# A change to a kernel

A Trainium2 kernel in Tile for eight cores. Each change is traced through the code before it is run; then its result is given, and at the end why.

## The inputs

From the reference program:

~~~python
D_MODEL = 2048
BATCH = 1
SEQ = 256
DEPTH = 1
S5_WIDTH = D_MODEL // 2
S5_GROUP = 16
S5_GROUPS = S5_WIDTH // S5_GROUP
S5_STATE = 64
LRU_WIDTH = D_MODEL // 2
LRU_BLOCKS = 16
LRU_BLOCK = LRU_WIDTH // LRU_BLOCKS
CONV_WIDTH = 4
LRU_C = 8.0
HEAD_DIM = 128
N_HEADS = 8
ATTN_WIDTH = N_HEADS * HEAD_DIM
Q_BLOCK = 128
N_BRANCH = 3
D_FF = 4 * D_MODEL
IN_COLS = S5_WIDTH + LRU_WIDTH + 3 * ATTN_WIDTH + N_BRANCH * D_MODEL
EPS = 1e-6
kernel_name = "hybrid_s5_rglru_stickbreak_gated"
~~~

## The kernel

This version passes the check below. Parts that the changes do not touch are left out, as marked.

~~~python
import contextlib
import itertools
import math
from concourse import mybir, bass
bf = mybir.dt.bfloat16
f32 = mybir.dt.float32
i32 = mybir.dt.int32
AX = ("core_a", "core_b", "hbm")
OP = mybir.AluOpType
AF = mybir.ActivationFunctionType
MAGIC = 12582912.0
TWO_PI = 2.0 * math.pi
def input_shard_spec():
    return {
        "s5_lam_re": (None, AX, None), "s5_lam_im": (None, AX, None), "s5_log_dt": (None, AX),
        "s5_b_re": (None, AX, None, None), "s5_b_im": (None, AX, None, None),
        "s5_c_re": (None, AX, None, None), "s5_c_im": (None, AX, None, None),
        "s5_d": (None, AX), "s5_w_glu": (None, None, AX), "s5_b_glu": (None, AX),
        "lru_conv_w": (None, None, AX), "lru_conv_b": (None, AX),
        "lru_w_r": (None, AX, None, None), "lru_b_r": (None, AX, None),
        "lru_w_i": (None, AX, None, None), "lru_b_i": (None, AX, None), "lru_lambda": (None, AX),
        "w_br_s5": (None, None, AX), "w_br_lru": (None, None, AX), "w_br_attn": (None, None, AX),
# ... lines 23 to 25 left out
def kernel(tc, ins, outs):
    nc = tc.nc
    out = outs[0]
    with contextlib.ExitStack() as st:
# ... lines 30 to 37 left out
        def G(shape, dt, name):
            return pool.tile(shape, dt, name=name)
        def P(shape, dt, name, bufs=1):
            return prep.tile(shape, dt, name=name, bufs=bufs)
        def T(shape, dt, name, bufs=1):
            return (late or early).tile(shape, dt, name=name, bufs=bufs)
        BANKS = {"a": 3, "b": 2, "c": 3}
        ring = itertools.cycle("acacacbb")
        def ps(shape, dt=f32, tag=None):
            tag = tag or next(ring)
            return pp.tile(shape, dt, name="ps" + tag, tag="ps" + tag, bufs=BANKS[tag])
        def W(shape, name, offset):
            return wpool.tile(shape, bf, name=name, offset=offset)
        st.enter_context(tc.manual_schedule(engines={mybir.EngineType.PE, mybir.EngineType.Pool, mybir.EngineType.SP}))
        ge_all = G([128, 8, 256], bf, "ge_all")
        y_all = [G([128, 8, 256], bf, f"y_all{b}") for b in range(3)]
        m_all = [G([128, 8, 2, 128], bf, f"m_all{h}") for h in range(2)]
        hg_all = [G([128, 8, 2, 128], bf, f"hg_all{h}") for h in range(2)]
        shared = [ge_all, *y_all, *m_all, *hg_all]
        V = nc.vector
        ident = G([128, 128], bf, "ident")
        nc.gpsimd.memset(ident[:], 1.0)
        nc.gpsimd.affine_select(out=ident[:], in_=ident[:], pattern=[[-1, 128]], compare_op=OP.is_equal, fill=0.0, base=0, channel_multiplier=1)
        ti = T([128, 64], i32, "ti")
        nc.gpsimd.iota(ti[:], pattern=[[1, 64]], base=0, channel_multiplier=0)
        tf = T([128, 64], f32, "tf")
        nc.vector.tensor_copy(out=tf[:], in_=ti[:])
        mC = T([128, 2], f32, "mC")
        mi = T([128, 2], i32, "mi")
        nc.gpsimd.iota(mi[:], pattern=[[16, 2]], base=0, channel_multiplier=1)
        V.tensor_scalar(out=mi[:], in0=mi[:], scalar1=16, scalar2=None, op0=OP.bitwise_and)
        V.tensor_scalar(out=mC[:], in0=mi[:], scalar1=0, scalar2=None, op0=OP.is_equal)
        mB = T([128, 2], f32, "mB")
        nc.gpsimd.memset(mB[:], 1.0)
        nc.gpsimd.affine_select(out=mB[:], in_=mB[:], pattern=[[-64, 2]], compare_op=OP.is_ge, fill=0.0, base=0, channel_multiplier=1)
        nc.gpsimd.affine_select(out=mB[:], in_=mB[:], pattern=[[64, 2]], compare_op=OP.is_ge, fill=0.0, base=63, channel_multiplier=-1)
        m4 = T([128, 4], f32, "m4")
        nc.gpsimd.memset(m4[:], 1.0)
# ... lines 76 to 85 left out
        SYNC = mybir.DependencyInfo(mybir.DependencyClass.Sync, mybir.DependencyReason.DATA)
        hist = []
        def load(dst, src, us, paced=True, hold=None):
            d = nc.sync.dma_start(out=dst, in_=src)
            if hold is not None:
                tc.add_manual_dep(d.ins, hold.ins.name, SYNC, reason="after the exchange is sent")
            if paced:
                acc = 0.0
                for i in range(len(hist) - 1, -1, -1):
                    if acc >= 2.4:
                        tc.add_manual_dep(d.ins, hist[i][0].ins.name, SYNC, reason="bounded DMA queue")
                        break
                    acc += hist[i][1]
            hist.append((d, us))
        x2 = ins["x"][0].rearrange("(h p) n -> p h n", p=128)
        xt = P([128, 2, 2048], bf, "xt")
# ... lines 102 to 106 left out
        wn = [W([128, 16, 128], f"wn{i}", 4096 * i) for i in range(5)]
        wg = [W([128, 16, 256], f"wg{i}", 20480 + 8192 * i) for i in range(3)]
        def load_n(i, parts=1, paced=True):
            n = 16 // parts
            for q in range(parts):
                load(wn[i][:, n * q:n * q + n], w_in[:, n * q:n * q + n, bass.ds(pid * 128 + 1024 * i, 128)], 2.92 / parts, paced)
        load_n(0, 2, False)
        RA = T([25, 128], bf, "RA")
        RB = T([17, 128], bf, "RB")
# ... lines 116 to 133 left out
        for i in (2, 1, 0):
            if i == 1:
                load(wglu[:], ins["s5_w_glu"][0].rearrange("(j p) n -> p j n", p=128), 1.46)
            for q in range(2):
                load(wg[i][:, 8 * q:8 * q + 8], w_in[:, 8 * q:8 * q + 8, bass.ds(pid * 256 + 5120 + 2048 * i, 256)], 1.6)
        wbr = [G([128, 8, 256], bf, f"wbr{i}") for i in range(3)]
        for i, n in ((2, "w_br_attn"), (1, "w_br_lru"), (0, "w_br_s5")):
            load(wbr[i][:], ins[n][0].rearrange("(j p) n -> p j n", p=128), 1.6)
        xo = G([128, 2, 256], bf, "xo")
        load(xo[:], x2[:, :, bass.ds(pid * 256, 256)], 0.4)
        wout = G([128, 16, 256], bf, "wout")
        wo = ins["w_out"][0].rearrange("(j p) n -> p j n", p=128)
        for q in range(2):
            load(wout[:, 8 * q:8 * q + 8], wo[:, 8 * q:8 * q + 8], 1.6)
        wup = G([128, 16, 1024], bf, "wup")
        wu = ins["w_up"][0].rearrange("(j p) n -> p j n", p=128)
        def load_up(q, hold=None, parts=(0, 1)):
            for k in parts:
                load(wup[:, 8 * k:8 * k + 8, 256 * q:256 * q + 256], wu[:, 8 * k:8 * k + 8, 256 * q:256 * q + 256], 1.6, hold=hold if k == parts[0] else None)
        wdn = [W([128, 2, 8, 256], f"wdn{q}", (0, 8192, 20480, 28672)[q]) for q in range(4)]
        wd = ins["w_down"][0].rearrange("(r m p) n -> p r m n", p=128, m=8)
        def load_dn(q):
            for k in range(2):
                load(wdn[q][:, k], wd[:, :, 2 * q + k], 1.6)
        warm = ps([128, 128], tag="c")
        for _ in range(70):
            nc.tensor.matmul(warm[:], lhsT=ident[:], rhs=ident[:], start=True, stop=True)
        NOSYNC = mybir.DependencyInfo(mybir.DependencyClass.NoSync, mybir.DependencyReason.DATA)
        def after(inst, *prev):
            for p in prev:
                tc.add_manual_dep(inst.ins, p.ins.name, NOSYNC, reason="issue order")
            return inst
        R3 = T([4, 2, 64], bf, "R3")
        nc.vector.tensor_copy(out=R3[:], in_=ldt[:].unsqueeze(2).to_broadcast([4, 2, 64]))
        pT = ps([128, 29], bf, tag="b")
        nc.tensor.transpose(out=pT[:, 4:29], in_=RA[:], identity=ident[0:25, 0:25])
        nc.tensor.transpose(out=pT[:, 0:4], in_=R3[:].rearrange("a b c -> a (b c)"), identity=ident[0:4, 0:4])
        pc = G([128, 29], f32, "pc")
        V.tensor_copy(out=pc[:], in_=pT[:])
        g1 = lambda j: pc[:, 4 + j:5 + j]
        ss = T([128, 2, 2], f32, "ss")
        junk = P([128, 1024], bf, "junk")
        junk2 = P([128, 1024], bf, "junk2")
        sq_i = None
        for h in range(2):
            sq_i = nc.scalar.activation(out=junk[:], in_=xt[:, h, 1024:2048], func=AF.Square, scale=2048 ** -0.5, accum_out=ss[:, h, 0:1])
            V.scalar_tensor_tensor(out=junk2[:], in0=xt[:, h, 0:1024], scalar=1.0 / 2048, in1=xt[:, h, 0:1024], op0=OP.mult, op1=OP.mult, accum_out=ss[:, h, 1:2])
        ms = T([128, 2], f32, "ms")
        rstd1 = T([128, 2], f32, "rstd1")
        diag = T([128, 2, 128], bf, "diag")
        xT = G([128, 16, 256], bf, "xT")
        for h in range(2):
            V.tensor_scalar(out=ms[:, h:h + 1], in0=ss[:, h, 0:1], scalar1=ss[:, h, 1:2], scalar2=1e-6, op0=OP.add, op1=OP.add)
            pw_i = nc.gpsimd.tensor_tensor(out=rstd1[:, h:h + 1], in0=ms[:, h:h + 1], in1=neghalf[:, 0:1], op=OP.pow)
            V.tensor_scalar(out=diag[:, h], in0=ident[:], scalar1=rstd1[:, h:h + 1], scalar2=None, op0=OP.mult)
        def late_dma(out, in_):
            after(nc.gpsimd.dma_start(out=out, in_=in_), pw_i)
        late_dma(out=RB[9:10, :], in_=ins["s5_d"][:])
        late_dma(out=RB[10:14, :], in_=ins["lru_conv_w"][0])
# ... lines 193 to 202 left out
        S = lambda i: sp[:, i, :]
        dt_, zr, fr = S(0), S(1), S(2)
        after(nc.scalar.activation(out=dt_, in_=ldtc, func=AF.Exp), tbl0)
        V.tensor_tensor(out=zr, in0=lre, in1=dt_, op=OP.mult)
        pw = T([128, 3, 5, 4], f32, "pw")
        jb = tf[:, 0:5].unsqueeze(2).to_broadcast([128, 5, 4])
        V.tensor_tensor(out=pw[:, 2], in0=jb, in1=zr.unsqueeze(1).to_broadcast([128, 5, 4]), op=OP.mult)
# ... lines 210 to 213 left out
        V.scalar_tensor_tensor(out=la[:, 0:1], in0=lam, scalar=-1.0, in1=lam, op0=OP.mult, op1=OP.max)
        after(nc.scalar.activation(out=la[:, 1:2], in_=la[:, 0:1], func=AF.Exp, scale=-1.0), tbl0)
        ln_i = nc.scalar.activation(out=la[:, 2:3], in_=la[:, 1:2], func=AF.Ln, bias=1.0)
        tbl1 = after(nc.scalar.preload_act_table_set("silu_and_others"), rj_i, ln_i, sq_i)
        V.scalar_tensor_tensor(out=S(3), in0=lim, scalar=1.0 / TWO_PI, in1=dt_, op0=OP.mult, op1=OP.mult)
        V.tensor_scalar(out=S(4), in0=S(3), scalar1=MAGIC, scalar2=MAGIC, op0=OP.add, op1=OP.subtract)
        V.tensor_tensor(out=fr, in0=S(3), in1=S(4), op=OP.subtract)
        V.tensor_tensor(out=pw[:, 0], in0=jb, in1=fr.unsqueeze(1).to_broadcast([128, 5, 4]), op=OP.mult)
        V.tensor_scalar(out=pw[:, 1], in0=pw[:, 0], scalar1=0.25, scalar2=None, op0=OP.add)
        rnd0 = T([128, 2, 5, 4], f32, "rnd0")
        V.tensor_scalar(out=rnd0[:], in0=pw[:, 0:2], scalar1=MAGIC, scalar2=MAGIC, op0=OP.add, op1=OP.subtract)
        V.tensor_tensor(out=rnd0[:], in0=pw[:, 0:2], in1=rnd0[:], op=OP.subtract)
        KS = TWO_PI * (1 - 1e-7)
        tr = T([128, 2, 5, 4], f32, "tr")
        i1 = after(nc.scalar.activation(out=S(5), in_=fr, func=AF.Sin, scale=math.pi), tbl1)
        i2 = after(nc.scalar.activation(out=S(6), in_=zr, func=AF.Tanh, scale=0.5), tbl1)
        i3 = after(nc.scalar.activation(out=tr[:], in_=rnd0[:], func=AF.Sin, scale=KS), tbl1)
        lp = T([128, 2, 5, 4], f32, "lp")
        V.tensor_tensor(out=lp[:], in0=rj[:].unsqueeze(1).to_broadcast([128, 2, 5, 4]), in1=tr[:], op=OP.mult)
        lpr, lpi = lp[:, 1], lp[:, 0]
        V.tensor_tensor(out=S(13), in0=lre, in1=lre, op=OP.mult)
        V.tensor_tensor(out=S(14), in0=lim, in1=lim, op=OP.mult)
        V.tensor_tensor(out=S(13), in0=S(13), in1=S(14), op=OP.add)
        V.reciprocal(out=S(14), in_=S(13))
        V.tensor_scalar(out=S(7), in0=S(6), scalar1=-1.0, scalar2=1.0, op0=OP.mult, op1=OP.add)
        V.reciprocal(out=S(8), in_=S(7))
        V.scalar_tensor_tensor(out=S(9), in0=S(6), scalar=2.0, in1=S(8), op0=OP.mult, op1=OP.mult)
        V.scalar_tensor_tensor(out=S(10), in0=S(5), scalar=-2.0, in1=S(5), op0=OP.mult, op1=OP.mult)
        V.scalar_tensor_tensor(out=S(11), in0=S(10), scalar=1.0, in1=S(9), op0=OP.add, op1=OP.mult)
        nre, nim = S(12), lpi[:, 1]
        V.tensor_tensor(out=nre, in0=S(11), in1=S(10), op=OP.add)
        V.tensor_tensor(out=S(15), in0=nre, in1=lre, op=OP.mult)
        V.tensor_tensor(out=S(16), in0=nim, in1=lim, op=OP.mult)
        V.tensor_tensor(out=S(17), in0=nim, in1=lre, op=OP.mult)
        V.tensor_tensor(out=S(18), in0=nre, in1=lim, op=OP.mult)
        V.tensor_tensor(out=S(15), in0=S(15), in1=S(16), op=OP.add)
        V.tensor_tensor(out=S(17), in0=S(17), in1=S(18), op=OP.subtract)
        kap = T([128, 2, 4], f32, "kap")
        V.tensor_tensor(out=kap[:, 0], in0=S(15), in1=S(14), op=OP.mult)
        V.tensor_tensor(out=kap[:, 1], in0=S(17), in1=S(14), op=OP.mult)
        kl = T([128, 2, 4, 4], f32, "kl")
        klt = T([128, 2, 4, 4], f32, "klt")
        kb = lambda i: kap[:, i].unsqueeze(1).to_broadcast([128, 4, 4])
        V.tensor_tensor(out=kl[:, 0], in0=kb(0), in1=lpr[:, 0:4], op=OP.mult)
        V.tensor_tensor(out=klt[:, 0], in0=kb(1), in1=lpi[:, 0:4], op=OP.mult)
        V.tensor_tensor(out=kl[:, 1], in0=kb(0), in1=lpi[:, 0:4], op=OP.mult)
        V.tensor_tensor(out=klt[:, 1], in0=kb(1), in1=lpr[:, 0:4], op=OP.mult)
        V.tensor_tensor(out=kl[:, 0], in0=kl[:, 0], in1=klt[:, 0], op=OP.subtract)
        V.tensor_tensor(out=kl[:, 1], in0=kl[:, 1], in1=klt[:, 1], op=OP.add)
        pu = ps([128, 256], tag="c")
        def u_mm(j):
            nc.tensor.matmul(pu[:], lhsT=wn[0][:, j], rhs=xT[:, j], start=(j == 0), stop=(j == 15))
        for j in range(16):
            px = ps([128, 256], tag="a")
            for h in range(2):
                nc.tensor.matmul(px[:, 128 * h:128 * h + 128], lhsT=xt[:, h, 128 * j:128 * j + 128], rhs=diag[:, h], start=True, stop=True)
            if j % 2:
                xt_i = V.tensor_scalar(out=xT[:, j], in0=px[:], scalar1=g1(j), scalar2=None, op0=OP.mult)
            else:
                nc.scalar.activation(out=xT[:, j], in_=px[:], func=AF.Copy, scale=g1(j))
            if j > 2:
                u_mm(j - 3)
        for j in range(13, 16):
            u_mm(j)
        us = T([128, 256], bf, "us")
        nc.scalar.activation(out=us[:], in_=pu[:], func=AF.Copy)
        def proj(w, c0=0, rev=False):
            p = ps([128, 256], tag="a")
            for j in range(16):
                nc.tensor.matmul(p[:], lhsT=w[:, j, c0:c0 + 128], rhs=xT[:, j], start=(j == 0), stop=(j == 15))
            return p
        pbb = P([128, 2, 4, 4, 16], f32, "pbb")
        t4 = P([128, 2, 4, 4, 16], f32, "t4")
        bb = lambda i: Bn[:, i].unsqueeze(1).to_broadcast([128, 4, 4, 16])
        lb = lambda i: kl[:, i].unsqueeze(3).to_broadcast([128, 4, 4, 16])
        pbe = P([128, 2, 16, 2, 16], bf, "pbe")
        nc.gpsimd.tensor_tensor(out=pbb[:, 1], in0=bb(0), in1=lb(1), op=OP.mult)
        V.tensor_tensor(out=t4[:, 1], in0=bb(1), in1=lb(0), op=OP.mult)
        nc.gpsimd.tensor_tensor(out=pbb[:, 1], in0=pbb[:, 1], in1=t4[:, 1], op=OP.add)
        V.tensor_tensor(out=pbb[:, 0], in0=bb(0), in1=lb(0), op=OP.mult)
        V.tensor_tensor(out=t4[:, 0], in0=bb(1), in1=lb(1), op=OP.mult)
        V.tensor_tensor(out=pbb[:, 0], in0=pbb[:, 0], in1=t4[:, 0], op=OP.subtract)
        for i in range(2):
            src = pbb[:, i].rearrange("p j k c -> p (j k) c")
            V.tensor_scalar(out=pbe[:, i, :, 0], in0=src, scalar1=mB[:, 0:1], scalar2=None, op0=OP.mult)
            nc.scalar.activation(out=pbe[:, i, :, 1], in_=src, func=AF.Copy, scale=mB[:, 1:2])
        pbf = pbe[:].rearrange("p i (j k) g c -> p i j k (g c)", j=4)
        u4k = T([128, 4, 256], bf, "u4k")
        for k in range(4):
            V.tensor_scalar(out=u4k[:, k], in0=us[:], scalar1=m4[:, k:k + 1], scalar2=None, op0=OP.mult)
        cexp = P([128, 2, 2, 64], bf, "cexp")
        for g in range(2):
            after(V.tensor_scalar(out=cexp[:, :, g], in0=Cn[:], scalar1=mC[:, g:g + 1], scalar2=None, op0=OP.mult), xt_i)
        pct = ps([128, 2, 4, 32], tag="b")
        for i in range(2):
            nc.tensor.matmul(pct[:, i].rearrange("p a b -> p (a b)"), lhsT=cexp[:, i].rearrange("p a b -> p (a b)"), rhs=ident[:], start=True, stop=True)
        ct = P([128, 2, 4, 32], f32, "ct")
        nc.scalar.activation(out=ct[:], in_=pct[:], func=AF.Copy)
        cpad = P([128, 2, 640], bf, "cpad")
        nc.gpsimd.memset(cpad[:], 0.0)
        for i in range(2):
            nc.scalar.activation(out=cpad[:, i].rearrange("p (k s) -> p k s", s=160)[:, :, 0:32], in_=pct[:, i], func=AF.Copy, scale=(1.0, -1.0)[i])
        ph = P([128, 2, 4, 64], f32, "ph")
        rnd = P([128, 2, 4, 64], f32, "rnd")
        V.tensor_tensor(out=ph[:, 0], in0=tf[:].unsqueeze(1).to_broadcast([128, 4, 64]), in1=rnd0[:, 0, 4].unsqueeze(2).to_broadcast([128, 4, 64]), op=OP.mult)
        V.tensor_scalar(out=ph[:, 1], in0=ph[:, 0], scalar1=0.25, scalar2=None, op0=OP.add)
        V.tensor_scalar(out=rnd[:], in0=ph[:], scalar1=MAGIC, scalar2=MAGIC, op0=OP.add, op1=OP.subtract)
        V.tensor_tensor(out=rnd[:], in0=ph[:], in1=rnd[:], op=OP.subtract)
        tab = T([128, 2, 4, 64], bf, "tab")
        tab_i = after(nc.scalar.activation(out=tab[:], in_=rnd[:], func=AF.Sin, scale=KS), tbl1)
        after(nc.scalar.preload_act_table_set("gelu_apprx_tanh_and_others"), tab_i, i1, i2, i3)
        nc.vector.tensor_scalar(out=la[:, 3:4], in0=lam, scalar1=-1.0, scalar2=0.0, op0=OP.mult, op1=OP.max)
        nc.vector.tensor_scalar(out=la[:, 4:5], in0=la[:, 3:4], scalar1=la[:, 2:3], scalar2=-4.0, op0=OP.add, op1=OP.mult)
        mlru = la[:, 4:5]
        V.tensor_scalar(out=la[:, 5:6], in0=mlru, scalar1=2.0, scalar2=None, op0=OP.mult)
        mlru2 = la[:, 5:6]
        dec = T([128, 4, 2, 64], f32, "dec")
        nc.gpsimd.tensor_copy(out=dec[:].rearrange("p k i m -> p k (i m)"), in_=rj[:, 4].unsqueeze(2).to_broadcast([128, 4, 128]))
        nc.gpsimd.memset(dec[:, :, :, 0:1], 0.0)
        cab = T([128, 2, 4, 4, 32], bf, "cab")
        u4 = P([128, 2, 4, 4, 32], f32, "u4")
        cb4 = lambda i: ct[:, i].unsqueeze(1).to_broadcast([128, 4, 4, 32])
        lb4 = lambda i: lp[:, 1 - i, 1:5].unsqueeze(3).to_broadcast([128, 4, 4, 32])
        nc.gpsimd.tensor_tensor(out=u4[:, 0], in0=cb4(0), in1=lb4(0), op=OP.mult)
        nc.gpsimd.tensor_tensor(out=u4[:, 1], in0=cb4(1), in1=lb4(1), op=OP.mult)
        nc.gpsimd.tensor_tensor(out=cab[:, 0], in0=u4[:, 0], in1=u4[:, 1], op=OP.subtract)
        u5 = P([128, 2, 4, 4, 32], f32, "u5")
        nc.gpsimd.tensor_tensor(out=u5[:, 0], in0=cb4(0), in1=lb4(1), op=OP.mult)
        nc.gpsimd.tensor_tensor(out=u5[:, 1], in0=cb4(1), in1=lb4(0), op=OP.mult)
        nc.gpsimd.tensor_tensor(out=cab[:, 1], in0=u5[:, 0], in1=u5[:, 1], op=OP.add)
        cst = contextlib.ExitStack()
        cc = cst.enter_context(tc.collective(replica_groups=[list(range(8))], shared_outs=[t[:] for t in shared], sems=len(shared)))
        sems = iter(cc.sems)
        def exch(dst, src, **kw):
            sem = next(sems)
            inc = cc.remote_dma_broadcast_einops(dst, src, remote_sem=sem, **kw)
            trig = cc.last_trigger
            cc.wait_inc(sem, inc, acquire=[dst])
            return trig
        qk = T([128, 2, 256], bf, "qk")
        def qkproj(i):
            p = proj(wn[2 + i])
            if i == 0:
                nc.scalar.activation(out=qk[:, i], in_=p[:], func=AF.Copy)
            else:
                V.tensor_copy(out=qk[:, i], in_=p[:])
        qkproj(0)
        bT = T([128, 2, 4, 128], bf, "bT")
        for i in range(2):
            pb = ps([128, 4, 128], tag="b")
            for j in range(4):
                for k in range(4):
                    nc.tensor.matmul(pb[32 * k:32 * k + 32, j], lhsT=pbf[:, i, j, k], rhs=ident[:], start=True, stop=True, tile_position=(0, 32 * k))
            if i:
                V.tensor_copy(out=bT[:, i], in_=pb[:])
            else:
                nc.scalar.activation(out=bT[:, i], in_=pb[:], func=AF.Copy)
        qkproj(1)
        pT = ps([128, 17], bf, tag="c")
        nc.tensor.transpose(out=pT[:], in_=RB[:], identity=ident[0:17, 0:17])
        pd = G([128, 17], f32, "pd")
        V.tensor_copy(out=pd[:], in_=pT[:])
        hb = G([128, 12], f32, "hb")
        V.tensor_scalar(out=hb[:, 0:9], in0=pd[:, 0:9], scalar1=0.5, scalar2=None, op0=OP.mult)
        V.tensor_scalar(out=hb[:, 9:11], in0=pd[:, 15:17], scalar1=0.5, scalar2=None, op0=OP.mult)
        g2 = lambda c: pd[:, 6 + c:7 + c]
        dg = T([128, 128], bf, "dg")
        V.tensor_scalar(out=dg[:], in0=ident[:], scalar1=pd[:, 9:10], scalar2=None, op0=OP.mult)
# ... lines 382 to 392 left out
        V.tensor_tensor(out=mc[:], in0=pS[:], in1=cb, op=OP.mult)
        V.tensor_tensor(out=msn[:], in0=pS[:], in1=sb_, op=OP.mult)
        V.tensor_tensor(out=mc[:, :, 0], in0=mc[:, :, 0], in1=msn[:, :, 1], op=OP.add)
        V.tensor_tensor(out=mc[:, :, 1], in0=mc[:, :, 1], in1=msn[:, :, 0], op=OP.subtract)
        gs = T([128, 4, 2, 64], bf, "gs")
        fl = lambda t: t[:].rearrange("p a b c -> p (a b c)")
        V.tensor_tensor_scan(out=fl(gs), data0=fl(dec), data1=fl(mc), initial=0.0, op0=OP.mult, op1=OP.add)
        dc = T([128, 4, 2, 64], bf, "dc")
        ds = T([128, 4, 2, 64], bf, "ds")
        V.tensor_tensor(out=dc[:], in0=gs[:], in1=cb, op=OP.mult)
        V.tensor_tensor(out=ds[:], in0=gs[:], in1=sb_, op=OP.mult)
        V.tensor_tensor(out=dc[:, :, 0], in0=dc[:, :, 0], in1=ds[:, :, 1], op=OP.subtract)
        V.scalar_tensor_tensor(out=dc[:, :, 1], in0=dc[:, :, 1], scalar=-1.0, in1=ds[:, :, 0], op0=OP.mult, op1=OP.subtract)
# ... lines 406 to 418 left out
        py = ps([128, 4, 64], tag="b")
# ... lines 420 to 428 left out
        prs = contextlib.ExitStack()
        prep = prs.enter_context(tc.sbuf_pool(name="att", bufs=1, reuse_waits="tile"))
        ya = P([128, 256], bf, "ya")
        wts = {}
        def att_z(b):
            K = 128 * (b + 1)
# ... lines 435 to 448 left out
            wts[b] = wt
        def att_t(b):
            pt = ps([128, 2, 128], bf, tag="c")
            wT = P([128, 2, 128], bf, f"wT{b}")
            for kb in range(b + 1):
                nc.tensor.transpose(out=pt[:, kb], in_=wts[b][:, 128 * kb:128 * kb + 128], identity=ident[:])
            nc.scalar.activation(out=wT[:, :b + 1], in_=pt[:, :b + 1], func=AF.Copy)
            wts[b] = wT
        def att_o(b):
            po = ps([128, 128], tag="c")
            for kb in range(b + 1):
                nc.tensor.matmul(po[:], lhsT=vv[:, kb], rhs=wts[b][:, kb], start=(kb == 0), stop=(kb == b))
            nc.scalar.activation(out=ya[:, 128 * b:128 * b + 128], in_=po[:], func=AF.Copy)
# ... lines 462 to 466 left out
        V.tensor_scalar(out=xc[:], in0=pl[:], scalar1=cw(3), scalar2=pd[:, 14:15], op0=OP.mult, op1=OP.add)
# ... lines 468 to 470 left out
        V.scalar_tensor_tensor(out=xc[:, 3:], in0=pl[:, :253], scalar=cw(0), in1=xc[:, 3:], op0=OP.mult, op1=OP.add)
        V.tensor_copy(out=xcb[:], in_=xc[:])
        for j in range(4):
            for k in range(4):
                for i in range(2):
                    nc.tensor.matmul(py[32 * k:32 * k + 32, j, 1:64], lhsT=cab[:, i, j, k], rhs=dc[:, k, i, 0:63], start=False, stop=False, tile_position=(0, 32 * k))
        nc.tensor.matmul(py[:], lhsT=dg[:], rhs=usj, start=False, stop=True)
        ge = T([128, 256], bf, "ge")
        nc.scalar.activation(out=ge[:].rearrange("p (m j) -> p j m", j=4), in_=py[:], func=AF.Gelu_apprx_tanh)
        ge4 = T([128, 256], bf, "ge4")
        V.tensor_scalar(out=ge4[:], in0=ge[:], scalar1=0.25, scalar2=None, op0=OP.mult)
        exch(ge_all[:], ge[:], repeat="R p f -> S p R f")
        gt = G([128, 3, 2, 256], bf, "gt")
        def gate(b, c):
            p = proj(wg[b], 128 * c)
            nc.scalar.activation(out=gt[:, b, c], in_=p[:], func=AF.Tanh, scale=0.5, bias=hb[:, 2 * b + c:2 * b + c + 1])
        gate(2, 0)
        att_t(0)
        att_t(1)
        pri = ps([128, 2, 256], tag="c")
        tri = P([128, 2, 256], f32, "tri")
        for i in range(2):
            nc.tensor.matmul(pri[:, i], lhsT=wri[:, i].rearrange("p a b -> p (a b)"), rhs=xcb[:], start=True, stop=True)
            nc.scalar.activation(out=tri[:, i], in_=pri[:, i], func=AF.Tanh, scale=0.5, bias=hb[:, 9 + i:10 + i])
        tl = P([128, 256], f32, "tl")
        nc.scalar.activation(out=tl[:], in_=tri[:, 0], func=AF.Tanh, scale=mlru, bias=mlru)
        e2 = P([128, 2, 256], f32, "e2")
        nc.scalar.activation(out=e2[:, 1], in_=tri[:, 0], func=AF.Exp, scale=mlru2, bias=mlru2)
        nc.scalar.activation(out=e2[:, 0], in_=tri[:, 0], func=AF.Exp, scale=mlru, bias=mlru)
        s2l = P([128, 256], f32, "s2l")
        V.scalar_tensor_tensor(out=s2l[:], in0=e2[:, 1], scalar=1.0, in1=tl[:], op0=OP.add, op1=OP.mult)
        sq = P([128, 256], f32, "sq")
        nc.scalar.activation(out=sq[:], in_=s2l[:], func=AF.Sqrt, scale=-1.0)
        gx = P([128, 256], f32, "gx")
        V.scalar_tensor_tensor(out=gx[:], in0=tri[:, 1], scalar=1.0, in1=xc[:], op0=OP.add, op1=OP.mult)
        V.scalar_tensor_tensor(out=gx[:], in0=gx[:], scalar=0.25, in1=sq[:], op0=OP.mult, op1=OP.mult)
        yl = P([128, 256], bf, "yl")
        V.tensor_tensor_scan(out=yl[:], data0=e2[:, 0], data1=gx[:], initial=0.0, op0=OP.mult, op1=OP.add)
        gate(2, 1)
        att_o(0)
        att_o(1)
        exch(y_all[2][:], ya[:], repeat="R p f -> S p R f")
        gate(1, 0)
        exch(y_all[1][:], yl[:], repeat="R p f -> S p R f")
        pz = ps([128, 256], tag="b")
        for j in range(8):
            nc.tensor.matmul(pz[:], lhsT=wglu[:, j], rhs=ge_all[:, j], start=(j == 0), stop=(j == 7))
        tz = T([128, 256], bf, "tz")
        nc.scalar.activation(out=tz[:], in_=pz[:], func=AF.Tanh, scale=0.5, bias=hb[:, 8:9])
        ysf = T([128, 256], bf, "ysf")
        V.scalar_tensor_tensor(out=ysf[:], in0=tz[:], scalar=1.0, in1=ge4[:], op0=OP.add, op1=OP.mult)
        y0t = exch(y_all[0][:], ysf[:], repeat="R p f -> S p R f")
        gate(1, 1)
        gate(0, 0)
        gate(0, 1)
        prs.close()
        es.close()
        late = st.enter_context(tc.sbuf_pool(name="late", bufs=1, reuse_waits="tile"))
        fgb = T([128, 256], bf, "fgb")
        fgv = ins["final_norm_g"][bass.ds(pid * 256, 256)].rearrange("(a f) -> a f", a=1)
        hid_all = [[T([128, 8, 2, 128], bf, f"hid_all{m}{h}") for h in range(2)] for m in range(4)]
        sq_all = T([128, 8, 2], f32, "sq_all")
        fall = [W([128, 8, 258], f"fall{h}", 36864 + 4128 * h) for h in range(2)]
        hts = []
        hT = T([128, 2, 2, 128], bf, "hT")
        hgl = T([128, 2, 2, 128], bf, "hgl")
        load_up(0)
        load_up(1)
        load_up(2, y0t)
        trig = []
        for h in range(2):
            tsl = slice(128 * h, 128 * h + 128)
            mt = T([128, 3, 2, 128], bf, f"mt{h}")
            for b in (2, 1, 0):
                p = ps([128, 2, 128])
                for c in range(2):
                    for j in range(8):
                        nc.tensor.matmul(p[:, c], lhsT=wbr[b][:, j, 128 * c:128 * c + 128], rhs=y_all[b][:, j, tsl], start=(j == 0), stop=(j == 7))
                V.scalar_tensor_tensor(out=mt[:, b], in0=gt[:, b, :, tsl], scalar=1.0, in1=p[:], op0=OP.add, op1=OP.mult)
                if b == 1:
# ... lines 551 to 553 left out
            if h == 0:
                trig.append(mg_i)
            exch(m_all[h][:], mg[:], repeat="R p c f -> S p R c f")
        for h in range(2):
            ph2 = [ps([128, 128]) for _ in range(2)]
            for c in range(2):
                nc.tensor.matmul(ph2[c][:], lhsT=xo[:, h, 128 * c:128 * c + 128], rhs=ident[:], start=True, stop=False)
                for j in range(16):
                    nc.tensor.matmul(ph2[c][:], lhsT=wout[:, j, 128 * c:128 * c + 128], rhs=m_all[h][:, j // 2, j % 2], start=False, stop=(j == 15))
                hg_i = nc.scalar.activation(out=hgl[:, h, c], in_=ph2[c][:], func=AF.Copy, scale=g2(c))
            if h == 0:
                trig.append(hg_i)
            exch(hg_all[h][:], hgl[:, h], repeat="R p c f -> S p R c f")
            for c in range(2):
                V.tensor_copy(out=hT[:, h, c], in_=ph2[c][:])
        def h_tokens(h):
            pt = ps([128, 2, 128], bf)
            for c in range(2):
                nc.tensor.transpose(out=pt[:, c], in_=hT[:, h, c], identity=ident[:])
            ht = T([128, 256], bf, f"ht{h}")
            V.tensor_copy(out=ht[:], in_=pt[:].rearrange("p a b -> p (a b)"))
            hts.append(ht)
        load_up(3, trig[0], (0,))
        load_up(3, trig[1], (1,))
        for q in range(4):
            load_dn(q)
        nc.sync.dma_start(out=fgb[:], in_=fgv.to_broadcast([128, 256]))
        cst.close()
        shared = [*itertools.chain(*hid_all), sq_all, *fall]
        ring = itertools.cycle("ac")
        with tc.collective(replica_groups=[list(range(8))], shared_outs=[t[:] for t in shared], sems=len(shared)) as cc:
            sems = iter(cc.sems)
            junk = T([128, 256], bf, "junk")
            hid = T([128, 2, 8, 128], bf, "hid")
            sq_own = T([128, 2], f32, "sq_own")
            ri = T([128, 4], f32, "ri")
            def up(m, h):
                p = ps([128, 128])
                for j in range(16):
                    nc.tensor.matmul(p[:], lhsT=wup[:, j, 128 * m:128 * m + 128], rhs=hg_all[h][:, j // 2, j % 2], start=(j == 0), stop=(j == 15))
                rl = T([128, 128], bf, "rl", 2)
                nc.scalar.activation(out=rl[:], in_=p[:], func=AF.Relu)
                V.tensor_tensor(out=hid[:, h, m], in0=rl[:], in1=rl[:], op=OP.mult)
            def up2(q, h):
                up(2 * q, h)
                up(2 * q + 1, h)
                exch(hid_all[q][h][:], hid[:, h, 2 * q:2 * q + 2], repeat="R p c f -> S p R c f")
            po = [ps([128, 256], tag="b") for h in range(2)]
            def down(q, h):
                for i in range(2):
                    for r in range(8):
                        nc.tensor.matmul(po[h][:], lhsT=hid_all[q][h][:, r, i], rhs=wdn[q][:, i, r], start=(q + r + i == 0), stop=(q == 3 and r == 7 and i == 1))
            def finish(h):
                h2 = T([128, 256], f32, f"h2{h}")
                rf = T([128, 4], f32, f"rf{h}")
                fo = T([128, 258], bf, f"fo{h}")
                V.scalar_tensor_tensor(out=h2[:], in0=po[h][:], scalar=ri[:, 2 + h:3 + h], in1=hts[h][:], op0=OP.mult, op1=OP.add)
                nc.scalar.activation(out=junk[:], in_=h2[:], func=AF.Square, accum_out=rf[:, 3:4])
                V.tensor_tensor(out=fo[:, 0:256], in0=h2[:], in1=fgb[:], op=OP.mult)
                V.tensor_copy(out=fo[:, 256:257], in_=rf[:, 3:4])
                V.tensor_tensor(out=fo[:, 257:258], in0=rf[:, 3:4], in1=fo[:, 256:257], op=OP.subtract)
                exch(fall[h][:], fo[:], repeat="R p f -> S p R f")
                V.tensor_reduce(out=rf[:, 0:1], in_=fall[h][:, :, 256:258], axis=mybir.AxisListType.XY, op=OP.add)
                V.tensor_scalar(out=rf[:, 1:2], in0=rf[:, 0:1], scalar1=1.0 / 2048, scalar2=1e-6, op0=OP.mult, op1=OP.add)
                nc.gpsimd.tensor_tensor(out=rf[:, 2:3], in0=rf[:, 1:2], in1=neghalf[:, 0:1], op=OP.pow)
                fin = T([128, 8, 256], bf, f"fin{h}")
                ov = out[0, 128 * h:128 * h + 128, :].rearrange("p (a b) -> p a b", a=8)
                V.tensor_scalar(out=fin[:, 0:5], in0=fall[h][:, 0:5, 0:256], scalar1=rf[:, 2:3], scalar2=None, op0=OP.mult)
                nc.scalar.activation(out=fin[:, 5:8], in_=fall[h][:, 5:8, 0:256], func=AF.Copy, scale=rf[:, 2:3])
                nc.sync.dma_start(out=ov[:, 0:5], in_=fin[:, 0:5])
                nc.sync.dma_start(out=ov[:, 5:8], in_=fin[:, 5:8])
            for q, h in ((0, 0), (1, 0), (0, 1), (1, 1)):
                up2(q, h)
            for h in range(2):
                h_tokens(h)
                nc.scalar.activation(out=junk[:], in_=hts[h][:], func=AF.Square, accum_out=sq_own[:, h:h + 1])
            exch(sq_all[:], sq_own[:], repeat="R p f -> S p R f")
            for q, h in ((2, 0), (2, 1), (3, 0), (3, 1)):
                up2(q, h)
            V.tensor_reduce(out=ri[:, 0:2], in_=sq_all[:].rearrange("p r h -> p h r"), axis=mybir.AxisListType.X, op=OP.add)
            V.tensor_scalar(out=ri[:, 0:2], in0=ri[:, 0:2], scalar1=1.0 / 2048, scalar2=1e-6, op0=OP.mult, op1=OP.add)
            V.reciprocal(out=ri[:, 2:4], in_=ri[:, 0:2])
# ... lines 636 to 642 left out
~~~

## The check

Each version is built for the chip and then run in the instruction-level simulator with its race detector on. The run must end, and the outputs must be finite and agree with the reference within bounds. A version can fail by a data race, a semaphore race, a deadlock, NaN or inf, wrong values, a read of memory that it has not written, or a refusal by the build. The simulator fills memory that was never written with NaN and refuses most reads of bytes that still belong to an earlier tile. Tile gives a tile its slot at its first write; tiles of one tag take their slots in the order in which the code first writes them, while other ready work may be reordered; a deadlock over slots is found when the kernel is built.

## Change 1, to the kernel above

~~~diff
--- before.py
+++ after.py
@@ -52,8 +52,14 @@
         ge_all = G([128, 8, 256], bf, "ge_all")
         y_all = [G([128, 8, 256], bf, f"y_all{b}") for b in range(3)]
         m_all = [G([128, 8, 2, 128], bf, f"m_all{h}") for h in range(2)]
-        hg_all = [G([128, 8, 2, 128], bf, f"hg_all{h}") for h in range(2)]
-        shared = [ge_all, *y_all, *m_all, *hg_all]
+        hgf = [G([128, 8 * 258], bf, f"hg_all{h}") for h in range(2)]
+        hg_all = [t[:, 0:2048].rearrange("p (r c f) -> p r c f", r=8, c=2) for t in hgf]
+        fall = [t[:].rearrange("p (r f) -> p r f", r=8) for t in hgf]
+        hid3 = [G([128, 8, 2, 128], bf, f"hid3{h}") for h in range(2)]
+        v4 = lambda t: t[:].rearrange("p r (c f) -> p r c f", c=2)
+        hid_all = [[v4(ge_all), v4(y_all[1])], [v4(y_all[0]), v4(y_all[2])], [t[:] for t in m_all], [t[:] for t in hid3]]
+        sq_all = G([128, 8, 2], f32, "sq_all")
+        shared = [ge_all, *y_all, *m_all, *hgf, *hid3, sq_all]
         V = nc.vector
         ident = G([128, 128], bf, "ident")
         nc.gpsimd.memset(ident[:], 1.0)
@@ -143,8 +149,7 @@
         load(xo[:], x2[:, :, bass.ds(pid * 256, 256)], 0.4)
         wout = G([128, 16, 256], bf, "wout")
         wo = ins["w_out"][0].rearrange("(j p) n -> p j n", p=128)
-        for q in range(2):
-            load(wout[:, 8 * q:8 * q + 8], wo[:, 8 * q:8 * q + 8], 1.6)
+        load(wout[:, 0:8], wo[:, 0:8], 1.6)
         wup = G([128, 16, 1024], bf, "wup")
         wu = ins["w_up"][0].rearrange("(j p) n -> p j n", p=128)
         def load_up(q, hold=None, parts=(0, 1)):
@@ -172,8 +177,8 @@
         V.tensor_copy(out=pc[:], in_=pT[:])
         g1 = lambda j: pc[:, 4 + j:5 + j]
         ss = T([128, 2, 2], f32, "ss")
-        junk = P([128, 1024], bf, "junk")
-        junk2 = P([128, 1024], bf, "junk2")
+        junk = W([128, 1024], "junk", 20480)
+        junk2 = W([128, 1024], "junk2", 22528)
         sq_i = None
         for h in range(2):
             sq_i = nc.scalar.activation(out=junk[:], in_=xt[:, h, 1024:2048], func=AF.Square, scale=2048 ** -0.5, accum_out=ss[:, h, 0:1])
@@ -234,10 +239,8 @@
         V.tensor_tensor(out=S(13), in0=lre, in1=lre, op=OP.mult)
         V.tensor_tensor(out=S(14), in0=lim, in1=lim, op=OP.mult)
         V.tensor_tensor(out=S(13), in0=S(13), in1=S(14), op=OP.add)
-        V.reciprocal(out=S(14), in_=S(13))
         V.tensor_scalar(out=S(7), in0=S(6), scalar1=-1.0, scalar2=1.0, op0=OP.mult, op1=OP.add)
-        V.reciprocal(out=S(8), in_=S(7))
-        V.scalar_tensor_tensor(out=S(9), in0=S(6), scalar=2.0, in1=S(8), op0=OP.mult, op1=OP.mult)
+        V.scalar_tensor_tensor(out=S(9), in0=S(6), scalar=2.0, in1=S(7), op0=OP.mult, op1=OP.divide)
         V.scalar_tensor_tensor(out=S(10), in0=S(5), scalar=-2.0, in1=S(5), op0=OP.mult, op1=OP.mult)
         V.scalar_tensor_tensor(out=S(11), in0=S(10), scalar=1.0, in1=S(9), op0=OP.add, op1=OP.mult)
         nre, nim = S(12), lpi[:, 1]
@@ -249,8 +252,8 @@
         V.tensor_tensor(out=S(15), in0=S(15), in1=S(16), op=OP.add)
         V.tensor_tensor(out=S(17), in0=S(17), in1=S(18), op=OP.subtract)
         kap = T([128, 2, 4], f32, "kap")
-        V.tensor_tensor(out=kap[:, 0], in0=S(15), in1=S(14), op=OP.mult)
-        V.tensor_tensor(out=kap[:, 1], in0=S(17), in1=S(14), op=OP.mult)
+        V.tensor_tensor(out=kap[:, 0], in0=S(15), in1=S(13), op=OP.divide)
+        V.tensor_tensor(out=kap[:, 1], in0=S(17), in1=S(13), op=OP.divide)
         kl = T([128, 2, 4, 4], f32, "kl")
         klt = T([128, 2, 4, 4], f32, "klt")
         kb = lambda i: kap[:, i].unsqueeze(1).to_broadcast([128, 4, 4])
@@ -267,7 +270,7 @@
             px = ps([128, 256], tag="a")
             for h in range(2):
                 nc.tensor.matmul(px[:, 128 * h:128 * h + 128], lhsT=xt[:, h, 128 * j:128 * j + 128], rhs=diag[:, h], start=True, stop=True)
-            if j % 2:
+            if j % 2 and j < 15:
                 xt_i = V.tensor_scalar(out=xT[:, j], in0=px[:], scalar1=g1(j), scalar2=None, op0=OP.mult)
             else:
                 nc.scalar.activation(out=xT[:, j], in_=px[:], func=AF.Copy, scale=g1(j))
@@ -286,7 +289,7 @@
         t4 = P([128, 2, 4, 4, 16], f32, "t4")
         bb = lambda i: Bn[:, i].unsqueeze(1).to_broadcast([128, 4, 4, 16])
         lb = lambda i: kl[:, i].unsqueeze(3).to_broadcast([128, 4, 4, 16])
-        pbe = P([128, 2, 16, 2, 16], bf, "pbe")
+        pbe = W([128, 2, 16, 2, 16], "pbe", 24576)
         nc.gpsimd.tensor_tensor(out=pbb[:, 1], in0=bb(0), in1=lb(1), op=OP.mult)
         V.tensor_tensor(out=t4[:, 1], in0=bb(1), in1=lb(0), op=OP.mult)
         nc.gpsimd.tensor_tensor(out=pbb[:, 1], in0=pbb[:, 1], in1=t4[:, 1], op=OP.add)
@@ -304,18 +307,10 @@
         cexp = P([128, 2, 2, 64], bf, "cexp")
         for g in range(2):
             after(V.tensor_scalar(out=cexp[:, :, g], in0=Cn[:], scalar1=mC[:, g:g + 1], scalar2=None, op0=OP.mult), xt_i)
-        pct = ps([128, 2, 4, 32], tag="b")
-        for i in range(2):
-            nc.tensor.matmul(pct[:, i].rearrange("p a b -> p (a b)"), lhsT=cexp[:, i].rearrange("p a b -> p (a b)"), rhs=ident[:], start=True, stop=True)
-        ct = P([128, 2, 4, 32], f32, "ct")
-        nc.scalar.activation(out=ct[:], in_=pct[:], func=AF.Copy)
-        cpad = P([128, 2, 640], bf, "cpad")
-        nc.gpsimd.memset(cpad[:], 0.0)
-        for i in range(2):
-            nc.scalar.activation(out=cpad[:, i].rearrange("p (k s) -> p k s", s=160)[:, :, 0:32], in_=pct[:, i], func=AF.Copy, scale=(1.0, -1.0)[i])
         ph = P([128, 2, 4, 64], f32, "ph")
         rnd = P([128, 2, 4, 64], f32, "rnd")
-        V.tensor_tensor(out=ph[:, 0], in0=tf[:].unsqueeze(1).to_broadcast([128, 4, 64]), in1=rnd0[:, 0, 4].unsqueeze(2).to_broadcast([128, 4, 64]), op=OP.mult)
+        ph_i = V.tensor_tensor(out=ph[:, 0], in0=tf[:].unsqueeze(1).to_broadcast([128, 4, 64]), in1=rnd0[:, 0, 4].unsqueeze(2).to_broadcast([128, 4, 64]), op=OP.mult)
+        after(ph_i, xt_i)
         V.tensor_scalar(out=ph[:, 1], in0=ph[:, 0], scalar1=0.25, scalar2=None, op0=OP.add)
         V.tensor_scalar(out=rnd[:], in0=ph[:], scalar1=MAGIC, scalar2=MAGIC, op0=OP.add, op1=OP.subtract)
         V.tensor_tensor(out=rnd[:], in0=ph[:], in1=rnd[:], op=OP.subtract)
@@ -327,6 +322,42 @@
         mlru = la[:, 4:5]
         V.tensor_scalar(out=la[:, 5:6], in0=mlru, scalar1=2.0, scalar2=None, op0=OP.mult)
         mlru2 = la[:, 5:6]
+        cst = contextlib.ExitStack()
+        cc = cst.enter_context(tc.collective(replica_groups=[list(range(8))], shared_outs=[t[:] for t in shared], sems=16))
+        sems = iter(cc.sems)
+        def exch(dst, src, **kw):
+            sem = next(sems)
+            inc = cc.remote_dma_broadcast_einops(dst, src, remote_sem=sem, **kw)
+            trig = cc.last_trigger
+            cc.wait_inc(sem, inc, acquire=[dst])
+            return trig
+        group = []
+        def exch_group(dst, src, last, **kw):
+            if not group:
+                group.append([next(sems), 0, []])
+            sem, inc, dsts = group[0]
+            inc += cc.remote_dma_broadcast_einops(dst, src, remote_sem=sem, **kw)
+            group[0] = [sem, inc, dsts + [dst]]
+            if last:
+                cc.wait_inc(sem, inc, acquire=dsts + [dst])
+                group.clear()
+        qk = T([128, 2, 256], bf, "qk")
+        def qkproj(i):
+            p = proj(wn[2 + i])
+            if i == 0:
+                nc.scalar.activation(out=qk[:, i], in_=p[:], func=AF.Copy)
+            else:
+                V.tensor_copy(out=qk[:, i], in_=p[:])
+        qkproj(0)
+        pct = ps([128, 2, 4, 32], tag="b")
+        for i in range(2):
+            nc.tensor.matmul(pct[:, i].rearrange("p a b -> p (a b)"), lhsT=cexp[:, i].rearrange("p a b -> p (a b)"), rhs=ident[:], start=True, stop=True)
+        ct = P([128, 2, 4, 32], f32, "ct")
+        nc.scalar.activation(out=ct[:], in_=pct[:], func=AF.Copy)
+        cpad = P([128, 2, 640], bf, "cpad")
+        nc.gpsimd.memset(cpad[:], 0.0)
+        for i in range(2):
+            nc.scalar.activation(out=cpad[:, i].rearrange("p (k s) -> p k s", s=160)[:, :, 0:32], in_=pct[:, i], func=AF.Copy, scale=(1.0, -1.0)[i])
         dec = T([128, 4, 2, 64], f32, "dec")
         nc.gpsimd.tensor_copy(out=dec[:].rearrange("p k i m -> p k (i m)"), in_=rj[:, 4].unsqueeze(2).to_broadcast([128, 4, 128]))
         nc.gpsimd.memset(dec[:, :, :, 0:1], 0.0)
@@ -341,23 +372,6 @@
         nc.gpsimd.tensor_tensor(out=u5[:, 0], in0=cb4(0), in1=lb4(1), op=OP.mult)
         nc.gpsimd.tensor_tensor(out=u5[:, 1], in0=cb4(1), in1=lb4(0), op=OP.mult)
         nc.gpsimd.tensor_tensor(out=cab[:, 1], in0=u5[:, 0], in1=u5[:, 1], op=OP.add)
-        cst = contextlib.ExitStack()
-        cc = cst.enter_context(tc.collective(replica_groups=[list(range(8))], shared_outs=[t[:] for t in shared], sems=len(shared)))
-        sems = iter(cc.sems)
-        def exch(dst, src, **kw):
-            sem = next(sems)
-            inc = cc.remote_dma_broadcast_einops(dst, src, remote_sem=sem, **kw)
-            trig = cc.last_trigger
-            cc.wait_inc(sem, inc, acquire=[dst])
-            return trig
-        qk = T([128, 2, 256], bf, "qk")
-        def qkproj(i):
-            p = proj(wn[2 + i])
-            if i == 0:
-                nc.scalar.activation(out=qk[:, i], in_=p[:], func=AF.Copy)
-            else:
-                V.tensor_copy(out=qk[:, i], in_=p[:])
-        qkproj(0)
         bT = T([128, 2, 4, 128], bf, "bT")
         for i in range(2):
             pb = ps([128, 4, 128], tag="b")
@@ -487,6 +501,7 @@
         gate(2, 0)
         att_t(0)
         att_t(1)
+        gate(2, 1)
         pri = ps([128, 2, 256], tag="c")
         tri = P([128, 2, 256], f32, "tri")
         for i in range(2):
@@ -506,7 +521,6 @@
         V.scalar_tensor_tensor(out=gx[:], in0=gx[:], scalar=0.25, in1=sq[:], op0=OP.mult, op1=OP.mult)
         yl = P([128, 256], bf, "yl")
         V.tensor_tensor_scan(out=yl[:], data0=e2[:, 0], data1=gx[:], initial=0.0, op0=OP.mult, op1=OP.add)
-        gate(2, 1)
         att_o(0)
         att_o(1)
         exch(y_all[2][:], ya[:], repeat="R p f -> S p R f")
@@ -528,15 +542,11 @@
         late = st.enter_context(tc.sbuf_pool(name="late", bufs=1, reuse_waits="tile"))
         fgb = T([128, 256], bf, "fgb")
         fgv = ins["final_norm_g"][bass.ds(pid * 256, 256)].rearrange("(a f) -> a f", a=1)
-        hid_all = [[T([128, 8, 2, 128], bf, f"hid_all{m}{h}") for h in range(2)] for m in range(4)]
-        sq_all = T([128, 8, 2], f32, "sq_all")
-        fall = [W([128, 8, 258], f"fall{h}", 36864 + 4128 * h) for h in range(2)]
         hts = []
         hT = T([128, 2, 2, 128], bf, "hT")
         hgl = T([128, 2, 2, 128], bf, "hgl")
+        load(wout[:, 8:16], wo[:, 8:16], 1.6, hold=y0t)
         load_up(0)
-        load_up(1)
-        load_up(2, y0t)
         trig = []
         for h in range(2):
             tsl = slice(128 * h, 128 * h + 128)
@@ -563,7 +573,7 @@
                 hg_i = nc.scalar.activation(out=hgl[:, h, c], in_=ph2[c][:], func=AF.Copy, scale=g2(c))
             if h == 0:
                 trig.append(hg_i)
-            exch(hg_all[h][:], hgl[:, h], repeat="R p c f -> S p R c f")
+            hg_t = exch(hg_all[h], hgl[:, h], repeat="R p c f -> S p R c f")
             for c in range(2):
                 V.tensor_copy(out=hT[:, h, c], in_=ph2[c][:])
         def h_tokens(h):
@@ -573,16 +583,15 @@
             ht = T([128, 256], bf, f"ht{h}")
             V.tensor_copy(out=ht[:], in_=pt[:].rearrange("p a b -> p (a b)"))
             hts.append(ht)
-        load_up(3, trig[0], (0,))
-        load_up(3, trig[1], (1,))
+        load_up(1, trig[0], (0,))
+        load_up(1, trig[1], (1,))
+        load_up(2, hg_t)
+        load_up(3)
         for q in range(4):
             load_dn(q)
         nc.sync.dma_start(out=fgb[:], in_=fgv.to_broadcast([128, 256]))
-        cst.close()
-        shared = [*itertools.chain(*hid_all), sq_all, *fall]
         ring = itertools.cycle("ac")
-        with tc.collective(replica_groups=[list(range(8))], shared_outs=[t[:] for t in shared], sems=len(shared)) as cc:
-            sems = iter(cc.sems)
+        with cst:
             junk = T([128, 256], bf, "junk")
             hid = T([128, 2, 8, 128], bf, "hid")
             sq_own = T([128, 2], f32, "sq_own")
@@ -597,7 +606,7 @@
             def up2(q, h):
                 up(2 * q, h)
                 up(2 * q + 1, h)
-                exch(hid_all[q][h][:], hid[:, h, 2 * q:2 * q + 2], repeat="R p c f -> S p R c f")
+                exch_group(hid_all[q][h], hid[:, h, 2 * q:2 * q + 2], (q, h) in ((1, 0), (1, 1), (2, 1), (3, 0), (3, 1)), repeat="R p c f -> S p R c f")
             po = [ps([128, 256], tag="b") for h in range(2)]
             def down(q, h):
                 for i in range(2):
@@ -612,7 +621,7 @@
                 V.tensor_tensor(out=fo[:, 0:256], in0=h2[:], in1=fgb[:], op=OP.mult)
                 V.tensor_copy(out=fo[:, 256:257], in_=rf[:, 3:4])
                 V.tensor_tensor(out=fo[:, 257:258], in0=rf[:, 3:4], in1=fo[:, 256:257], op=OP.subtract)
-                exch(fall[h][:], fo[:], repeat="R p f -> S p R f")
+                exch(fall[h], fo[:], repeat="R p f -> S p R f")
                 V.tensor_reduce(out=rf[:, 0:1], in_=fall[h][:, :, 256:258], axis=mybir.AxisListType.XY, op=OP.add)
                 V.tensor_scalar(out=rf[:, 1:2], in0=rf[:, 0:1], scalar1=1.0 / 2048, scalar2=1e-6, op0=OP.mult, op1=OP.add)
                 nc.gpsimd.tensor_tensor(out=rf[:, 2:3], in0=rf[:, 1:2], in1=neghalf[:, 0:1], op=OP.pow)
~~~

### Trace

**Step 1. Hunks in order.**
- Shared buffers: `hgf` (2 x 4128 B) carries `hg_all` and `fall` as views. `hid_all` becomes views of `ge_all`, `y_all`, `m_all` and the new `hid3`. `sq_all` moves to G.
- `wout`: the second half is loaded later.
- `junk`, `junk2` and `pbe` move to W offsets 20480, 22528 and 24576.
- Two reciprocal uses become `OP.divide`.
- `xT[:, 15]` moves to ScalarE, so `xt_i` is now j=13. `ph_i` is placed after `xt_i`.
- The `pct`/`ct`/`cpad` block moves behind `qkproj(0)`. The collective opens earlier with `sems=16`, and `exch_group` is new.
- `gate(2, 1)` moves ahead of `pri`.
- The late tiles `hid_all`, `sq_all` and `fall` are removed, and the load order and holds change.
- One collective remains: `with cst`.
- `up2` uses `exch_group`, and `finish` sends to `fall[h]`.

**Step 2. Views and shapes.** `t[:, 0:2048]` splits as 8·2·128 = 2048. The `fall` view is 8·258 = 2064, the whole tile. `v4` turns [128,8,256] into [128,8,2,128], matching the `up2` source [128,2,128] with R=8. The uses `hg_all[h][:, j // 2, j % 2]` and `fall[h][:, :, 256:258]` index APs, and the two exchanges dropped their `[:]`. Columns 2048 to 2063 of `hgf` are first read after the `fall` exchange fills all 2064.

**Step 3. Are sixteen semaphores enough?** First layer: ge, y2, y1, y0 make 4; m makes 6; hg makes 8. Groups close at (1,0), (1,1), (2,1), (3,0), (3,1): 13. `sq_all` makes 14, and two `fall` exchanges make 16. For (0,0), `group` is empty and a semaphore is taken; (1,0) adds its increment and waits for the sum over both destinations. (0,1) and (1,1) repeat that. `sq_all` comes while `group` is empty. (2,0) and (2,1) share one; (3,0) and (3,1) are singles. A shared wait needs the full sum, so completion order inside a group does not matter. `iter(cc.sems)` is never reset, and sixteen calls to `next` meet sixteen entries.

**Step 4. Can a fast core overwrite `ge_all` or `y_all` on a slow core?** The old second collective separated these buffers; now only data flow does. hid(0,0) goes into `ge_all`. Core A sends it after `up(0,0)`, which reads `hg_all[0]` from every core. On core B that send follows `hg_i`, which reads `ph2`. PE is manually scheduled, and both halves of the branch loop, with all reads of `y_all`, stand before the `wout` matmuls. The TensorE page of the Trainium skill states that matmuls start and finish in program order, so B's reads of `y_all` are over before its `hg_all[0]` leaves. `ge_all` was read still earlier by `pz`. hid(1,0) into `y_all[0]` is covered although it needs only h=0, because the h=1 branch matmuls also precede `ph2`. (0,1) and (1,1) come later.

**Step 5. `m_all` as target.** hid(2,0) and hid(2,1) follow, in PE order, `up(0..3, 1)`, which needed `hg_all[1]` from all cores. B sent that after both `ph2[c]` accumulations over `m_all[1]` ended; `m_all[0]` was consumed before. No reader of either is left.

**Step 6. `fall` on top of `hg_all`.** `finish(0)` reads `po[0]`, whose stop is at q=3, needing `hid_all[3][0]` from every core. B sends that after `up(6,0)` and `up(7,0)`, its last readers of `hgf[0]`. For h=1, hid(3,1) follows `up(7,1)`. The `down` calls fall in left-out lines, but `po[h]` carries the dependence.

**Step 7. `junk`, `junk2` and `pbe` on the bytes of `wg[0]`.** `wg[0]` spans 20480 to 28672. `junk` ends at 22528, `junk2` at 24576, and `pbe` (2·16·2·16·2 B = 2048) at 26624. The code writes `wg[0]` earlier than these tiles. If it got its slot first, `pbe` would wait for `gate(0, 1)`, which stands behind the `pbf` matmuls on PE: a deadlock. Which is placed first? The tags differ, so trace order does not bind them; placement happens at first write. `wg[0]` is the last of the `(2, 1, 0)` loads. Behind `xt`, wn loads at 2.92, `wglu` at 1.46 and four wg halves at 1.6, each paced load synchronised with one about 2.4 us back, it becomes ready late. `junk` needs only `xt`. `pbe` needs `Bn` and `kl`, whose V chain begins from small inputs. That favours `pbe`, though the exact times rest partly on left-out loads.

**Step 8. With `pbe` first, does SP get stuck?** The `wg[0]` load waits for the `bT` matmuls, behind `u_mm` and `qkproj(0)`. The visible wg, `wbr` and `wout` loads are not their inputs; wn loads lie in or before left-out lines 116 to 133. No cycle is visible, only a delay.

**Step 9. Holds on SP.** The second `wout` half waits for `y0t`, which needs `ge_all`, `wglu` and `ysf`, not `wout`. `load_up(1)` waits for `mg_i` at h=0, then `hg_i` at h=0, after `wout` is already queued. `load_up(2, hg_t)` needs the h=1 `ph2`, again after `wout` is already queued. `load_up(3)` and `load_dn` follow. `up(0..3)` uses wup quarters 0 and 1, issued ahead. Each held load waits for work fed by earlier SP entries.

**Step 10. Arithmetic.** S(9) = (S(6)·2)/S(7), as before. `kap` divides S(15) and S(17) by S(13), which stays intact; S(14) now holds only `lim²`, already added. The operands are f32 in SBUF; the skill lists a hardware DIVIDE operation for VectorE.

**Step 11. Moved blocks.** `pct` is still the b tile ahead of the two `pb`; `ct` precedes `cb4` and `cpad` is set before its copies. `cc`, `exch` and `qk` precede their uses. AF.Copy is in every activation set, so running after the gelu preload is harmless. `gate(2, 1)` uses `wg[2]`, `hb[:, 5:6]` and an a bank. `xT[:, 15]` is written before `u_mm(15)`.

**Step 12. Space.** G gains 8192 for `hid3`, 64 for `hgf` and 64 for `sq_all`, while prep loses 4096 and 2048: about 2.1 KiB net early on. The late pool loses over 32 KiB. The totals lie in left-out lines.

**Step 13. Weighing.** No certain fault emerges. The riskiest new accesses are the remote overwrites of `y_all`, closed by PE order from the branch matmuls to `ph2` and by the `hg_all` receipt ahead of `up`. What remains is the placement order in step 7, which would appear as a build deadlock, and space. The forecast is a pass.

Verdict before the run: it passes the check (chance of passing: 73 in 100).

### Result

The version deadlocked.

~~~text
concourse.bass_interp.DeadlockException: Deadlock detected!
Tile junk_292 (needed by I-294, InstActivation from kernel.py::184) is waiting for a slot of tag 'offset=20480 bytes=2048 bufs=1 align_bytes=32' of pool 'wp' (bufs=1); live tiles on the bytes of that tag's free slots: wg0_164.
Tile junk2_293 (needed by I-295, InstTensorScalarPtr from kernel.py::185) is waiting for a slot of tag 'offset=22528 bytes=2048 bufs=1 align_bytes=32' of pool 'wp' (bufs=1); live tiles on the bytes of that tag's free slots: wg0_164.
If tiles on the same bytes must be live at the same time, give one of them other bytes, for example with offset= or a larger ring window.
Core 0, ins I-296, InstActivation from kernel.py::184 deadlocked waiting for instruction I-294, InstActivation from kernel.py::184 to complete in instruction I-296
Core 0, ins I-297, InstTensorScalarPtr from kernel.py::185 deadlocked waiting for instruction I-295, InstTensorScalarPtr from kernel.py::185 to complete in instruction I-297
Core 0, ins I-302, InstTensorScalarPtr from kernel.py::191 deadlocked waiting for instruction I-295, InstTensorScalarPtr from kernel.py::185 to complete in instruction I-302
Core 0, ins I-302, InstTensorScalarPtr from kernel.py::191 deadlocked waiting for instruction I-294, InstActivation from kernel.py::184 to complete in instruction I-302
Core 0, ins I-303, InstTensorTensor from kernel.py::192 deadlocked waiting for instruction I-302, InstTensorScalarPtr from kernel.py::191 to complete in instruction I-303
Core 0, ins I-304, InstTensorScalarPtr from kernel.py::193 deadlocked waiting for instruction I-303, InstTensorTensor from kernel.py::192 to complete in instruction I-304
Core 0, ins I-305, InstTensorScalarPtr from kernel.py::191 deadlocked waiting for instruction I-296, InstActivation from kernel.py::184 to complete in instruction I-305
[cut]
~~~

## Trying a fix

The message has `junk_292` (I-294, line 184) and `junk2_293` (I-295, line 185) waiting for bytes 20480 and 22528, held by `wg0_164`. The change moved both there, while the last pass of `for i in (2, 1, 0)` writes `wg[0]` earlier in the code. Overlapping tiles placed by offset keep first writes in program order, which step 7 rejects. `wg[0]` is freed only after `gate(0, 1)`, which reads `xT`. `xT` needs `diag`, `rstd1`, `ms` (I-302, line 191) and `ss`, so I-294 and I-295: a cycle. `pbe` at 24576 has the same slip; the message is cut. The `wg[0]` load has to come after the first writes of all three tiles. Other printed `W` bytes hold weights, and returning to `prep` costs 6 KiB, so the load moves behind the `bT` matmuls.

~~~diff
--- before.py
+++ after.py
@@ -138,5 +138,5 @@
             load_n(i)
         wglu = G([128, 8, 128], bf, "wglu")
-        for i in (2, 1, 0):
+        for i in (2, 1):
             if i == 1:
                 load(wglu[:], ins["s5_w_glu"][0].rearrange("(j p) n -> p j n", p=128), 1.46)
@@ -383,4 +383,6 @@
             else:
                 nc.scalar.activation(out=bT[:, i], in_=pb[:], func=AF.Copy)
+        for q in range(2):
+            load(wg[0][:, 8 * q:8 * q + 8], w_in[:, 8 * q:8 * q + 8, bass.ds(pid * 256 + 5120, 256)], 1.6)
         qkproj(1)
         pT = ps([128, 17], bf, tag="c")
~~~

`junk`, `junk2` and `pbe` now write first, and `wg[0]` waits only for their uses. Its consumers, `gate(0, 0)` and `gate(0, 1)`, stand far behind, and the SP entries before it feed none of those waits in a circle. The space total is unchanged from the failing version. The pacing history changes but stays backward looking. A fault hidden behind this deadlock, in the remote overwrites or the grouped semaphores, remains the main risk; a pass is likelier. Chance of passing: 72 in 100.

The patched version stopped with an error in the simulator.

~~~text
concourse.bass_interp.WorkerFailure: Worker process crashed during simulation: 1 (exit code 1), 2 (exit code 1), 3 (exit code 1), 4 (exit code 1), 5 (exit code 1), 6 (exit code 1), 7 (exit code 1), 8 (exit code 1)
Worker 1 raised NotImplementedError: DVE TensorScalarPtr wait:S[DVE_88]>=32 out=[dt.float32@sp_316_set+36:[[96, 128], [1, 4]]] in=[dt.float32@sp_316_set+24:[[96, 128], [1, 4]], 2, dt.float32@sp_316_set+28:[[96, 128], [1, 4]]] op0=AluOpType.mult reverse0=False op1=AluOpType.divide reverse1=False apply_transpose=False is_tensor_scalar_addr=False is_scalar_tensor_tensor=True is_tensor_tensor_scan=False negate_second_output=False  update:S[DVE_88]++1 layer=timed_kernel: divide has no VectorE implementation on trn2 (neuron-cc rejects it); use GpSimd
(The other workers' errors are in this exception's `raised`, and on stderr.)
~~~

### A second try, on top of the first

The first deadlock is gone, and the run now shows a fault that it hid: `divide` has no VectorE implementation on trn2. In the message the output is `sp_316_set+36`, with inputs at `+24`, `+28` and the scalar 2. With four values per `S(i)`, those are `S(9)`, `S(6)` and `S(7)`: the `scalar_tensor_tensor` whose `op1` the change turned into `OP.divide`. The two `kap` lines, dividing `S(15)` and `S(17)` by `S(13)`, make the same slip and would stop next. Step 10 took a hardware operation for an instruction's operator. The quotients need operations that VectorE has, so `V.reciprocal` into `S(8)` and `S(14)` followed by `OP.mult` returns, as in the passing version. GpSimd would put the work into Pool's manual order and add handovers between engines.

~~~diff
--- before.py
+++ after.py
@@ -241,5 +241,7 @@
         V.tensor_tensor(out=S(13), in0=S(13), in1=S(14), op=OP.add)
         V.tensor_scalar(out=S(7), in0=S(6), scalar1=-1.0, scalar2=1.0, op0=OP.mult, op1=OP.add)
-        V.scalar_tensor_tensor(out=S(9), in0=S(6), scalar=2.0, in1=S(7), op0=OP.mult, op1=OP.divide)
+        V.reciprocal(out=S(14), in_=S(13))
+        V.reciprocal(out=S(8), in_=S(7))
+        V.scalar_tensor_tensor(out=S(9), in0=S(6), scalar=2.0, in1=S(8), op0=OP.mult, op1=OP.mult)
         V.scalar_tensor_tensor(out=S(10), in0=S(5), scalar=-2.0, in1=S(5), op0=OP.mult, op1=OP.mult)
         V.scalar_tensor_tensor(out=S(11), in0=S(10), scalar=1.0, in1=S(9), op0=OP.add, op1=OP.mult)
@@ -253,6 +255,6 @@
         V.tensor_tensor(out=S(17), in0=S(17), in1=S(18), op=OP.subtract)
         kap = T([128, 2, 4], f32, "kap")
-        V.tensor_tensor(out=kap[:, 0], in0=S(15), in1=S(13), op=OP.divide)
-        V.tensor_tensor(out=kap[:, 1], in0=S(17), in1=S(13), op=OP.divide)
+        V.tensor_tensor(out=kap[:, 0], in0=S(15), in1=S(14), op=OP.mult)
+        V.tensor_tensor(out=kap[:, 1], in0=S(17), in1=S(14), op=OP.mult)
         kl = T([128, 2, 4, 4], f32, "kl")
         klt = T([128, 2, 4, 4], f32, "klt")
~~~

All three printed VectorE divisions are gone, and their replacements are the operations of the version that passed. `S(14)` is overwritten only after the sum in `S(13)` has read it, and nothing reuses `S(8)` or `S(14)` before their products. No tile or byte is added, and the build reached the simulator, so slots and space fit. What can still fail lies later in the run: remote writes over `ge_all`, `y_all`, `m_all` and `hgf`, or the grouped counts. Program order on PE covers these, so a pass is likelier. Chance of passing: 80 in 100.

The patched version passed the check.

The run confirms that both faults are gone in simulation; the patched version was not run on a chip. The patch cures them. It gives up the three `divide` lines and the early `wg[0]` load, which now stands behind `wbr`, `xo` and the first `wout` half and waits for the `pbf` matmuls. The first forecast's "waits only for their uses" is false: `load` also adds a pacing dependency on an earlier load. The two `kap` divisions never ran, so no run shows them refused alone. The first try's claim that the SP entries before the `wg[0]` load feed none of the waits in a circle rests partly on left-out lines 116 to 133; the passing run bears it out.

## Why change 1 failed

The deciding rule is that of tiles placed by offset which overlap, Tile keeps the first writes in program order, and each waits for the last use of the tiles written earlier on its bytes. Different tags do not lift it, and neither does the time at which a load becomes ready. Before the change `junk`, `junk2` and `pbe` were `P` tiles, off the `W` bytes, so the early `wg` loop could not hold them up.

`pbe` formed a second cycle in the changed version: its `bT` matmuls precede `gate(0, 1)` on PE.

The second fault has a rule of its own: an operator that VectorE does not implement on trn2 is refused, whatever its operands are. The passing kernel had used `V.reciprocal` and `OP.mult` there.

On a chip. The build stops while the instructions are being ordered, so no program exists and nothing reaches a chip.

On a chip. The build stops while the instructions are being ordered, so no program exists and nothing reaches a chip.

The trace in hindsight. Step 7 went wrong. It summed the ranges correctly and named the exact deadlock shape, but tested it only for `pbe`. `junk` was passed with "`junk` needs only `xt`", so its own cycle was never drawn.

"The tags differ, so trace order does not bind them" is false for tiles on the same bytes. The order was then settled by a guess about time, that the `wg[0]` load "becomes ready late", although the `wg` loop stands before all three tiles in the code. Step 8 rested on the assumed order and so described a mere delay. In the patched version the load does stand behind those tiles, and the wait that step 8 describes is then harmless.

Step 10 went wrong too. It checked the algebra and then took a DIVIDE operation inside the VectorE hardware as proof that `OP.divide` is allowed in a VectorE instruction. The first deadlock hid this until the second run. Step 13's "No certain fault emerges" and its forecast of a pass inherit both errors.

To carry over. When a tile moves onto the fixed offset bytes of another tile, compare where the code first writes each, because the earlier one in program order keeps the bytes; then follow its last use back, and if that use needs the moved tile, treat it as a slot deadlock instead of estimating arrival times. Check separately that the engine implements each new operator.
